# A change to a kernel

A Trainium2 kernel in Tile for eight cores. Each change is traced through the code before it is run; then its result is given, and at the end why.

## The reference

~~~python
import math
import jax, jax.numpy as jnp
from jax import lax
import numpy as np
D_MODEL = 1024
BATCH = 1
SEQ = 2048
DEPTH = 1
EXPAND = 2
D_INNER = EXPAND * D_MODEL
D_SB = D_INNER // 2
D_SSD = D_INNER - D_SB
SB_HEAD_DIM = 64
SB_HEADS = D_SB // SB_HEAD_DIM
SB_BLOCK = 128
SSD_HEAD_DIM = 64
SSD_HEADS = D_SSD // SSD_HEAD_DIM
SSD_GROUPS = 2
SSD_STATE = 128
SSD_CHUNK = 128
CONV_W = 4
CONV_DIM = D_SSD + 2 * SSD_GROUPS * SSD_STATE
D_IN_PROJ = 4 * D_SB + D_SSD + CONV_DIM + SSD_HEADS
EPS = 1e-6
kernel_name = "hymba_stickbreaking_ssd_layer"
def rmsnorm(x, w):
    xf = x.astype(jnp.float32)
    y = xf * lax.rsqrt(jnp.mean(xf * xf, axis=-1, keepdims=True) + EPS)
    return (y * w.astype(jnp.float32)).astype(x.dtype)
def causal_depthwise_conv(u, w, b):
    l = u.shape[1]
    up = jnp.pad(u, ((0, 0), (CONV_W - 1, 0), (0, 0)))
    out = b
    for i in range(CONV_W):
        out = out + up[:, i:i + l] * w[i]
    return out
def stick_breaking_attention(q, k, v):
    b, l, h, d = q.shape
    nb = l // SB_BLOCK
    scale = 1.0 / math.sqrt(d)
    qb = q.astype(jnp.float32).reshape(b, nb, SB_BLOCK, h, d).transpose(1, 0, 2, 3, 4)
    kf = k.astype(jnp.float32)
    vf = v.astype(jnp.float32)
    key_pos = jnp.arange(l)
    def block(args):
        qi, i = args
        z = jnp.einsum('bqhd,bkhd->bhqk', qi, kf) * scale
        q_pos = i * SB_BLOCK + jnp.arange(SB_BLOCK)
        mask = key_pos[None, :] < q_pos[:, None]
        log_keep = jnp.where(mask, jax.nn.log_sigmoid(-z), 0.0)
        rest = lax.cumsum(log_keep, axis=3, reverse=True) - log_keep
        w = jnp.where(mask, jnp.exp(jax.nn.log_sigmoid(z) + rest), 0.0)
        return jnp.einsum('bhqk,bkhd->bqhd', w, vf)
    o = lax.map(block, (qb, jnp.arange(nb)))
    return o.transpose(1, 0, 2, 3, 4).reshape(b, l, h, d)
def ssd_chunked(xh, dt, a, Bm, Cm):
    b, l, h, p = xh.shape
    g, n = Bm.shape[2], Bm.shape[3]
    hpg = h // g
    c = l // SSD_CHUNK
    Q = SSD_CHUNK
    x = (xh.astype(jnp.float32) * dt[..., None]).reshape(b, c, Q, g, hpg, p)
    dA = (dt * a).reshape(b, c, Q, g, hpg).transpose(0, 1, 3, 4, 2)
    Bc = Bm.astype(jnp.float32).reshape(b, c, Q, g, n)
    Cc = Cm.astype(jnp.float32).reshape(b, c, Q, g, n)
    a_cs = jnp.cumsum(dA, axis=-1)
    seg = a_cs[..., :, None] - a_cs[..., None, :]
    tri = jnp.tril(jnp.ones((Q, Q), dtype=bool))
    Lmat = jnp.exp(jnp.where(tri, seg, -jnp.inf))
    cb = jnp.einsum('bctgn,bcsgn->bcgts', Cc, Bc)
    wts = cb[:, :, :, None] * Lmat
    y_diag = jnp.einsum('bcgkts,bcsgkp->bctgkp', wts, x)
    decay_to_end = jnp.exp(a_cs[..., -1:] - a_cs)
    states = jnp.einsum('bcsgn,bcgks,bcsgkp->bcgkpn', Bc, decay_to_end, x)
    chunk_decay = jnp.exp(a_cs[..., -1])
    def step(carry, inp):
        st, dec = inp
        return carry * dec[..., None, None] + st, carry
    init = jnp.zeros((b, g, hpg, p, n), jnp.float32)
    _, states_in = lax.scan(step, init, (jnp.moveaxis(states, 1, 0), jnp.moveaxis(chunk_decay, 1, 0)))
    states_in = jnp.moveaxis(states_in, 0, 1)
    y_off = jnp.einsum('bctgn,bcgkpn,bcgkt->bctgkp', Cc, states_in, jnp.exp(a_cs))
    return (y_diag + y_off).reshape(b, l, h, p)
def hybrid_layer(x, norm_w, w_in, q_norm_w, k_norm_w, conv_w, conv_b, dt_bias,
                 A_log, D_skip, sb_norm_w, ssd_norm_w, w_out):
    b, l, _ = x.shape
    hn = rmsnorm(x, norm_w)
    proj = hn @ w_in
    i1 = D_SB; i2 = 2 * D_SB; i3 = 3 * D_SB; i4 = 4 * D_SB
    i5 = i4 + D_SSD; i6 = i5 + CONV_DIM
    q, k, v, z_sb, z_ssd, xBC, dt_raw = jnp.split(proj, [i1, i2, i3, i4, i5, i6], axis=-1)
    q = rmsnorm(q.reshape(b, l, SB_HEADS, SB_HEAD_DIM), q_norm_w)
    k = rmsnorm(k.reshape(b, l, SB_HEADS, SB_HEAD_DIM), k_norm_w)
    v = v.reshape(b, l, SB_HEADS, SB_HEAD_DIM)
    o_sb = stick_breaking_attention(q, k, v).reshape(b, l, D_SB).astype(x.dtype)
    y_sb = rmsnorm(o_sb * jax.nn.silu(z_sb), sb_norm_w)
    xBC = jax.nn.silu(causal_depthwise_conv(xBC, conv_w, conv_b))
    xs, Bm, Cm = jnp.split(xBC, [D_SSD, D_SSD + SSD_GROUPS * SSD_STATE], axis=-1)
    xs = xs.reshape(b, l, SSD_HEADS, SSD_HEAD_DIM)
    dt = jax.nn.softplus(dt_raw.astype(jnp.float32) + dt_bias.astype(jnp.float32))
    a = -jnp.exp(A_log.astype(jnp.float32))
    y = ssd_chunked(xs, dt, a,
                    Bm.reshape(b, l, SSD_GROUPS, SSD_STATE),
                    Cm.reshape(b, l, SSD_GROUPS, SSD_STATE))
    y = y + D_skip.astype(jnp.float32)[:, None] * xs.astype(jnp.float32)
    y = y.reshape(b, l, D_SSD).astype(x.dtype)
    y_ssd = rmsnorm(y * jax.nn.silu(z_ssd), ssd_norm_w)
    mixed = jnp.concatenate([y_sb, y_ssd], axis=-1)
    return x + mixed @ w_out
def setup_float32(seed: int = 0) -> dict:
    key = jax.random.key(0)
    ks = jax.random.split(key, 14)
    f32 = jnp.float32
    x = jax.random.normal(ks[0], (BATCH, SEQ, D_MODEL), f32)
    norm_w = 1.0 + 0.02 * jax.random.normal(ks[1], (DEPTH, D_MODEL), f32)
    w_in = jax.random.normal(ks[2], (DEPTH, D_MODEL, D_IN_PROJ), f32) * D_MODEL ** -0.5
    q_norm_w = 1.0 + 0.02 * jax.random.normal(ks[3], (DEPTH, SB_HEAD_DIM), f32)
    k_norm_w = 1.0 + 0.02 * jax.random.normal(ks[4], (DEPTH, SB_HEAD_DIM), f32)
    conv_w = jax.random.normal(ks[5], (DEPTH, CONV_W, CONV_DIM), f32) * CONV_W ** -0.5
    conv_b = 0.01 * jax.random.normal(ks[6], (DEPTH, CONV_DIM), f32)
    u = jax.random.uniform(ks[7], (DEPTH, SSD_HEADS), f32)
    dt0 = jnp.exp(u * (math.log(0.1) - math.log(0.001)) + math.log(0.001))
    dt_bias = dt0 + jnp.log(-jnp.expm1(-dt0))
    A_log = jnp.log(jax.random.uniform(ks[8], (DEPTH, SSD_HEADS), f32, minval=1.0, maxval=16.0))
    D_skip = 1.0 + 0.02 * jax.random.normal(ks[9], (DEPTH, SSD_HEADS), f32)
    sb_norm_w = 1.0 + 0.02 * jax.random.normal(ks[10], (DEPTH, D_SB), f32)
    ssd_norm_w = 1.0 + 0.02 * jax.random.normal(ks[11], (DEPTH, D_SSD), f32)
    w_out = jax.random.normal(ks[12], (DEPTH, D_INNER, D_MODEL), f32) * D_INNER ** -0.5
    return {"x": x, "norm_w": norm_w, "w_in": w_in, "q_norm_w": q_norm_w,
            "k_norm_w": k_norm_w, "conv_w": conv_w, "conv_b": conv_b,
            "dt_bias": dt_bias, "A_log": A_log, "D_skip": D_skip,
            "sb_norm_w": sb_norm_w, "ssd_norm_w": ssd_norm_w, "w_out": w_out}
def reference_float32(x, norm_w, w_in, q_norm_w, k_norm_w, conv_w, conv_b, dt_bias,
              A_log, D_skip, sb_norm_w, ssd_norm_w, w_out):
    for layer in range(DEPTH):
        x = hybrid_layer(x, norm_w[layer], w_in[layer], q_norm_w[layer], k_norm_w[layer],
                         conv_w[layer], conv_b[layer], dt_bias[layer], A_log[layer],
                         D_skip[layer], sb_norm_w[layer], ssd_norm_w[layer], w_out[layer])
    return x
_drawn_inputs = setup_float32
def setup_float32(seed=0):
    import zlib
    import numpy as np
    out = dict(_drawn_inputs(seed))
    spreads = {}
    factors = {'q_norm_w': 8.0,
     'k_norm_w': 8.0,
     'conv_b': 7.279,
     'D_skip': 7.032,
     'sb_norm_w': 5.843,
     'ssd_norm_w': 5.686}
    for name, (base, spread) in spreads.items():
        noise = np.random.default_rng([zlib.crc32(name.encode()), seed]).standard_normal(out[name].shape)
        drawn = base * np.exp(spread * noise) if base else spread * noise
        out[name] = __import__('jax').numpy.asarray(drawn.astype(out[name].dtype))
    for name, factor in factors.items():
        out[name] = (out[name] * factor).astype(out[name].dtype)
    return out
def setup_inputs():
    return {k: jnp.asarray(v).astype(jnp.bfloat16) for k, v in setup_float32(0).items()}
def reference(**inputs):
    out = reference_float32(**{k: v.astype(jnp.float32) for k, v in inputs.items()})
    return jax.tree.map(lambda v: v.astype(jnp.bfloat16), out)
~~~

## The kernel

This version passes the check below. Parts that the changes do not touch are left out, as marked.

~~~python
from concourse import bass, mybir
F32 = mybir.dt.float32
BF = mybir.dt.bfloat16
AF = mybir.ActivationFunctionType
ALU = mybir.AluOpType
AX = mybir.AxisListType
EPS = 1e-6
NEG = -29952.0
def input_shard_spec():
    return {}
def hi16(ap):
    names = " ".join("abcd"[i] for i in range(len(ap.shape) - 2))
    v = ap.bitcast(BF)
    return v.rearrange(f"p {names} (f two) -> p {names} f two", two=2)[..., 1]
def kernel(tc, ins, outs):
# ... lines 16 to 26 left out
    with es, nc.allow_non_contiguous_dma(reason="small parameter loads"):
        cst = es.enter_context(tc.tile_pool(name="cst", bufs=1))
        per = es.enter_context(tc.tile_pool(name="per", bufs=1))
        ps = es.enter_context(tc.tile_pool(name="ps", bufs=1, space=PS))
        early = ExitStack()
        spp = early.enter_context(tc.tile_pool(name="spp", bufs=1))
        def mmt(name, dt=F32, tag="mm", bufs=2):
            return ps.tile([128, 512 if dt == F32 else 1024], dt, name=name, tag=tag, bufs=bufs)
        st = per.tile([128, 2, 2, 1024], BF, name="st", tag="st", bufs=1)
        xo = st[:, 0]
        nc.sync.dma_start(out=xo[:, 0, :], in_=x[0, bass.ds(pid * 128, 128), :])
        nc.scalar.dma_start(out=xo[:, 1, :], in_=x[0, bass.ds(pid_act * 128 + 1024, 128), :])
        xr = per.tile([128, 2, 1024], BF, name="xr")
        ident = cst.tile([128, 128], BF, name="ident")
        nc.gpsimd.memset(ident[:], 0.0)
        nc.gpsimd.affine_select(out=ident[:], in_=ident[:], compare_op=ALU.not_equal, fill=1.0, base=0, pattern=[[-1, 128]], channel_multiplier=1)
        mhalf = cst.tile([128, 8], F32, name="mhalf")
        nc.vector.memset(mhalf[:], -0.5)
        nw = cst.tile([128, 8], BF, name="nw")
        nc.sync.dma_start(out=nw[:], in_=ins["norm_w"][0, :].rearrange("(k p) -> p k", p=128))
        W1 = per.tile([128, 8, 386], BF, name="W1", tag="W1", bufs=1)
        W2 = per.tile([128, 8, 256], BF, name="W2", tag="W2", bufs=1)
        W3 = per.tile([128, 8, 384], BF, name="W3", tag="W3", bufs=1)
        grp = pid // 4
        def wload(dst, off):
            n = dst.shape[2]
            return nc.sync.dma_start(out=dst, in_=w_in[0, :, bass.ds(off, n)].rearrange("(k p) c -> p k c", p=128))
        for s in range(3):
            wload(W1[:, :, s * 128:(s + 1) * 128], pid * 128 + s * 1024)
        wload(W1[:, :, 384:386], pid * 2 + 6656)
        qkw = cst.tile([128, 2], BF, name="qkw")
        hp = cst.tile([128, 3, 2], BF, name="hp")
        cw = cst.tile([128, 3, 5], BF, name="cw")
        onw = cst.tile([128, 16], BF, name="onw")
        def rsq(dst, src, scale, n):
            nc.gpsimd.tensor_scalar(out=dst, in0=src, scalar1=scale, scalar2=EPS, op0=ALU.mult, op1=ALU.add)
            nc.gpsimd.tensor_tensor(out=dst, in0=dst, in1=mhalf[:, 0:n], op=ALU.pow)
        def late_loads(behind):
            ld = []
            for h in range(2):
                ld.append(nc.sync.dma_start(out=qkw[h * 64:h * 64 + 64, 0:1], in_=ins["q_norm_w"][0, :].rearrange("(p o) -> p o", o=1)))
                ld.append(nc.sync.dma_start(out=qkw[h * 64:h * 64 + 64, 1:2], in_=ins["k_norm_w"][0, :].rearrange("(p o) -> p o", o=1)))
            for i, nm in enumerate(("dt_bias", "A_log", "D_skip")):
                ld.append(nc.sync.dma_start(out=hp[:, i, :], in_=ins[nm][0:1, bass.ds(pid * 2, 2)].to_broadcast([128, 2])))
            ld.append(wload(W3[:, :, 0:128], pid * 128 + 5120))
            ld.append(wload(W3[:, :, 128:256], grp * 128 + 6144))
            ld.append(wload(W3[:, :, 256:384], grp * 128 + 6400))
            for i, off in enumerate((pid * 128, grp * 128 + 1024, grp * 128 + 1280)):
                ld.append(nc.sync.dma_start(out=cw[:, i, 0:4], in_=ins["conv_w"][0, :, bass.ds(off, 128)].rearrange("w p -> p w")))
                ld.append(nc.sync.dma_start(out=cw[:, i, 4:5], in_=ins["conv_b"][0, bass.ds(off, 128)].rearrange("(p o) -> p o", o=1)))
            for s in range(2):
                ld.append(wload(W2[:, :, s * 128:(s + 1) * 128], pid * 128 + (3 + s) * 1024))
            for Q in range(4):
                ld.append(nc.sync.dma_start(out=xr[64 * (Q % 2):64 * (Q % 2) + 64, Q // 2, :], in_=x[0, bass.ds(pid * 64 + Q * 512, 64), :]))
            ld.append(nc.sync.dma_start(out=onw[:, 0:8], in_=ins["sb_norm_w"][0, :].rearrange("(k p) -> p k", p=128)))
            ld.append(nc.sync.dma_start(out=onw[:, 8:16], in_=ins["ssd_norm_w"][0, :].rearrange("(k p) -> p k", p=128)))
            for i in ld:
                tc.add_manual_dep(i.ins, behind.ins.name, mybir.DependencyInfo(mybir.DependencyClass.Sync, mybir.DependencyReason.DATA), reason="behind the all-gather")
        hT = [per.tile([128, 8, 8, 128], BF, name=f"hT{p}", tag="big", bufs=2) for p in range(2)]
        hown = [st[:, 1, p, :].rearrange("p (k t) -> p k t", k=8) for p in range(2)]
        for p in range(2):
            ssx = cst.tile([128, 1], F32, name=f"ssx{p}")
            hn = spp.tile([128, 1024], BF, name="hn", tag="hn", bufs=2)
            nc.scalar.activation(hn[:], xo[:, p, :], AF.Square, accum_out=ssx[:])
            rx = cst.tile([128, 1], F32, name=f"rx{p}")
            rsq(rx[:], ssx[:], 1.0 / 1024, 1)
            nc.vector.tensor_scalar(out=hn[:], in0=xo[:, p, :], scalar1=rx[:], scalar2=None, op0=ALU.mult)
            tpp = mmt("tpx", BF)
            for k in range(8):
                nc.tensor.transpose(tpp[:, k * 128:(k + 1) * 128], hn[:, k * 128:(k + 1) * 128], ident[:])
            hw = nc.vector.tensor_tensor(out=hown[p], in0=tpp[:].rearrange("p (k t) -> p k t", k=8),
                                         in1=nw[:].unsqueeze(2).to_broadcast([128, 8, 128]), op=ALU.mult)
            with tc.collective(replica_groups=groups, shared_outs=[hT[p][:]], sems=1) as cc:
                (rs,) = cc.sems
                inc = cc.remote_dma_broadcast_einops(hT[p][:].rearrange("p r k t -> p r (k t)"), st[:, 1, p, :], remote_sem=rs, repeat="R p f -> S p R f")
                cc.wait_inc(rs, inc, acquire=[hT[p][:]])
        def h_tile(T, k):
            return hT[T // 8][:, T % 8, k, :]
        late_loads(hw)
        ones = cst.tile([128, 128], BF, name="ones")
        nc.vector.memset(ones[:], 1.0)
        nones = cst.tile([128, 128], BF, name="nones")
        nc.vector.memset(nones[:], -1.0)
        ntri = cst.tile([128, 128], BF, name="ntri")
        nc.gpsimd.affine_select(out=ntri[:], in_=nones[:], compare_op=ALU.is_gt, fill=0.0, base=0, pattern=[[-1, 128]], channel_multiplier=1)
        zero = cst.tile([128, 128], BF, name="zero")
        nc.vector.memset(zero[:], 0.0)
        sbmask = cst.tile([128, 128], BF, name="sbmask")
        nc.gpsimd.affine_select(out=sbmask[:], in_=zero[:], compare_op=ALU.is_gt, fill=NEG, base=0, pattern=[[1, 128]], channel_multiplier=-1)
        sdmask = cst.tile([128, 128], BF, name="sdmask")
        nc.gpsimd.affine_select(out=sdmask[:], in_=zero[:], compare_op=ALU.is_ge, fill=NEG, base=0, pattern=[[1, 128]], channel_multiplier=-1)
        onesf = cst.tile([128, 128], F32, name="onesf")
        nc.vector.memset(onesf[:], 1.0)
        triuf = cst.tile([128, 128], F32, name="triuf")
        nc.gpsimd.affine_select(out=triuf[:], in_=onesf[:], compare_op=ALU.is_ge, fill=0.0, base=0, pattern=[[1, 128]], channel_multiplier=-1)
        triu = cst.tile([128, 128], BF, name="triu")
        nc.vector.tensor_copy(triu[:], triuf[:])
        qz = [per.tile([128, 2048], BF, name=f"qz{h}") for h in range(2)]
        for h in range(2):
            nc.vector.memset(qz[h][64 - 64 * h:128 - 64 * h, :], 0.0)
        kT = per.tile([128, 2048], BF, name="kT")
        v = per.tile([128, 16, 128], BF, name="v")
        dtr = per.tile([128, 16, 2], F32, name="dtr")
        wqk = cst.tile([128, 1], F32, name="wqk")
        nc.vector.tensor_scalar(out=wqk[:], in0=qkw[:, 0:1], scalar1=qkw[:, 1:2], scalar2=0.125, op0=ALU.mult, op1=ALU.mult)
        def proj_qkv(T):
# ... lines 133 to 149 stand in the diff
            nc.tensor.transpose(tq[:, 128:256], qf[:, 128:256], ident[:])
            sl = slice(T * 128, T * 128 + 128)
            for h in range(2):
# ... lines 153 to 158 stand in the diff
            for J in range(Q + 1):
                for h in range(2):
                    if J == Q:
                        Et[Q, J, h] = per.tile([128, 1280], BF, name=f"E{Q}{J}{h}")[:]
                    elif Q == 3:
                        Et[Q, J, h] = e3[:, 2 * J + h, :]
                    else:
                        Et[Q, J, h] = per.tile([128, 2048], BF, name=f"E{Q}{J}{h}")[:]
        DOFF = [0, 512, 896, 1152]
        def evw(Q, J, h, b):
            if J == Q:
# ... lines 170 to 270 stand in the diff
            r = nc.scalar.activation(*a, **kw)
            after(r, last_sp[0])
            return r
        def gates(Q):
            z4 = zh[:, 4 * Q:4 * Q + 4, :]
            th = lat.tile([128, 4, 256], BF, name="th", tag="th", bufs=2)
            actx(th[:], z4, AF.Tanh)
            nc.vector.scalar_tensor_tensor(out=z4, in0=th[:], scalar=1.0, in1=z4, op0=ALU.add, op1=ALU.mult)
        grecv = [[lat.tile([128, 8, 2, 64], BF, name=f"gr{i}{p}") for p in range(2)] for i in range(2)]
        def exchange(i, Q, gsend):
            dst = grecv[i][Q // 2][:, :, Q % 2, :]
            with tc.collective(replica_groups=groups, shared_outs=[dst], sems=1) as cc:
                (rs,) = cc.sems
                inc = cc.remote_dma_broadcast_einops(dst, gsend[:], remote_sem=rs, rearrange="R p S f -> S p R f")
                cc.wait_inc(rs, inc, acquire=[dst])
        def send4(i, g, Q):
            tp = mmt("tg", BF, tag="tp", bufs=1)
            for a in range(4):
                nc.tensor.transpose(tp[:, a * 128:(a + 1) * 128], g[:, a, :], ident[:])
            gsend = lat.tile([128, 8, 64], BF, name="gs", tag="gs", bufs=3)
            nc.vector.tensor_copy(gsend[:].rearrange("p a b -> p (a b)"), tp[:, 0:512])
            exchange(i, Q, gsend)
        def attn_B(Q):
            acc = lat.tile([128, 4, 2, 64], F32, name="oacc", tag="oacc", bufs=2)
            if Q > 0:
                Gq = cst.tile([128, 6, 2, 4], F32, name=f"G{Q}")
                actx(Gq[:, 0:2 * Q].rearrange("p a b c -> p (a b c)"), G[Q][:, 0:2 * Q, :].rearrange("p a b -> p (a b)"), AF.Exp, scale=-1.0)
            for J in range(Q, -1, -1):
                for h in range(2):
                    E = Et[Q, J, h]
                    actx(E, E, AF.Exp)
                for half in ([(0, 1, 2, 3)] if J == Q else [(2, 3), (0, 1)]):
                    o = mmt("o", tag="z0", bufs=2)
                    ov = o[:].rearrange("p (i h d) -> p i h d", i=4, h=2)
                    for i in range(4):
                        for h in range(2):
                            bs = [b for b in half if J < Q or b <= i]
                            for n, b in enumerate(bs):
                                e, off = evw(Q, J, h, b)
                                nc.tensor.matmul(ov[:, i, h, :], lhsT=e[:, i * 128 - off:i * 128 - off + 128], rhs=v[:, 4 * J + b, 64 * h:64 * h + 64],
                                                 start=(n == 0), stop=(n == len(bs) - 1))
                    if J == Q:
                        nc.vector.tensor_copy(acc[:], ov)
                    else:
                        tmp = lat.tile([128, 4, 2, 64], F32, name="otmp", tag="otmp", bufs=2)
                        gb = Gq[:, 2 * J + half[0] // 2, :, :].rearrange("p h i -> p i h").unsqueeze(3).to_broadcast([128, 4, 2, 64])
                        nc.vector.tensor_tensor(out=tmp[:], in0=ov, in1=gb, op=ALU.mult)
                        nc.gpsimd.tensor_tensor(out=acc[:], in0=acc[:], in1=tmp[:], op=ALU.add)
            g = lat.tile([128, 4, 128], BF, name="gsb", tag="g", bufs=2)
            nc.vector.tensor_tensor(out=g[:], in0=acc[:].rearrange("p i h d -> p i (h d)"), in1=zh[:, 4 * Q:4 * Q + 4, 0:128], op=ALU.mult)
            send4(0, g, Q)
        ab = cst.tile([128, 2], F32, name="ab")
        dtb = dts[:].rearrange("p (a b) -> p a b", b=2)
        dA = lat.tile([128, 16, 2], F32, name="dA")
        dAh = lat.tile([128, 32], BF, name="dAh")
        dAl = lat.tile([128, 32], BF, name="dAl")
        acs = lat.tile([128, 32], F32, name="acs")
        ea = lat.tile([128, 16, 2], F32, name="ea")
        de = lat.tile([128, 16, 2], F32, name="de")
        dec = lat.tile([128, 16, 2], F32, name="dec")
        diagD = cst.tile([128, 128], BF, name="diagD")
        state = lat.tile([128, 128], F32, name="state")
        fl = lambda t: t[:].rearrange("p a b -> p (a b)")
        def ssd_setup():
            actx(ab[:], hp[:, 1, :], AF.Exp)
            nab = cst.tile([128, 2], F32, name="nab")
            nc.vector.tensor_scalar(out=nab[:], in0=ab[:], scalar1=-1.0, scalar2=None, op0=ALU.mult)
            nc.vector.tensor_tensor(out=dA[:], in0=dtb, in1=nab[:].unsqueeze(1).to_broadcast([128, 16, 2]), op=ALU.mult)
            nc.vector.tensor_copy(dAh[:], fl(dA))
            nc.vector.tensor_tensor(out=dAl[:], in0=fl(dA), in1=dAh[:], op=ALU.subtract)
            a1 = mmt("a1", tag="cs", bufs=1)
            nc.tensor.matmul(a1[:, 0:32], lhsT=triuf[:], rhs=fl(dA), start=True, stop=True)
            a2 = mmt("a2")
            nc.tensor.matmul(a2[:, 0:32], lhsT=onesf[:], rhs=fl(dA), start=True, stop=True)
            nc.vector.tensor_copy(acs[:], a1[:, 0:32])
            dd = lat.tile([128, 32], F32, name="dd")
            nc.vector.tensor_tensor(out=dd[:], in0=a2[:, 0:32], in1=acs[:], op=ALU.subtract)
            actx(fl(de), dd[:], AF.Exp)
            actx(fl(ea), acs[:], AF.Exp)
            actx(fl(dec), a2[:, 0:32], AF.Exp)
            for h in range(2):
                hsl = slice(64 * h, 64 * h + 64)
                nc.vector.tensor_scalar(out=diagD[:, hsl], in0=ident[:, hsl], scalar1=hp[:, 2, h:h + 1], scalar2=None, op0=ALU.mult)
            nc.vector.memset(state[:], 0.0)
        def ssd4(c0):
            yd = mmt("yd", tag="z1", bufs=2)
            yo = mmt("yo", tag="z1", bufs=2)
            for c2 in (c0, c0 + 2):
                ar = mmt("ar")
                for a in range(4):
                    ch = c2 * 2 + a
                    sl = ar[:, a * 128:(a + 1) * 128]
                    nc.tensor.matmul(sl, lhsT=dAh[:, ch:ch + 1].to_broadcast([128, 128]), rhs=triu[:], start=True, stop=False)
                    nc.tensor.matmul(sl, lhsT=dAl[:, ch:ch + 1].to_broadcast([128, 128]), rhs=triu[:], start=False, stop=False)
                    nc.tensor.matmul(sl, lhsT=ident[:], rhs=sdmask[:], start=False, stop=True)
                seg = lat.tile([128, 4, 128], F32, name="seg", tag="seg", bufs=1)
                nc.vector.tensor_tensor(out=seg[:], in0=ar[:].rearrange("p (a t) -> p a t", a=4), in1=acs[:, c2 * 2:c2 * 2 + 4].unsqueeze(2).to_broadcast([128, 4, 128]), op=ALU.subtract)
                L = lat.tile([128, 2, 2, 128], BF, name="L", tag="L", bufs=2)
                actx(L[:].rearrange("p c h t -> p (c h t)"), seg[:].rearrange("p a t -> p (a t)"), AF.Exp)
                cb = mmt("cb")
                for a in range(2):
                    cs = slice((c2 + a) * 128, (c2 + a) * 128 + 128)
                    nc.tensor.matmul(cb[:, a * 128:a * 128 + 128], lhsT=xbc[1][:, cs], rhs=xbc[2][:, cs], start=True, stop=True)
                wt = lat.tile([128, 2, 2, 128], BF, name="wt", tag="wt", bufs=2)
                nc.vector.tensor_tensor(out=wt[:], in0=cb[:, 0:256].rearrange("p (c t) -> p c t", c=2).unsqueeze(2).to_broadcast([128, 2, 2, 128]), in1=L[:], op=ALU.mult)
                for a in range(2):
                    c = c2 + a
                    ci = c - c0
                    cs = slice(c * 128, c * 128 + 128)
                    tp = mmt("tx", BF, tag="tp", bufs=1)
                    nc.tensor.transpose(tp[:, 0:128], xbc[0][:, cs], ident[:])
                    nc.tensor.transpose(tp[:, 128:256], xbc[1][:, cs], ident[:])
                    xdt = lat.tile([128, 2, 64], BF, name="xdt", tag="xdt", bufs=2)
                    nc.vector.tensor_tensor(out=xdt[:], in0=tp[:, 0:128].rearrange("p (h d) -> p h d", h=2), in1=dtb[:, c, :].unsqueeze(2).to_broadcast([128, 2, 64]), op=ALU.mult)
                    bt = lat.tile([128, 128], BF, name="bt", tag="bt", bufs=2)
                    nc.scalar.copy(bt[:], tp[:, 128:256])
                    xde = lat.tile([128, 2, 64], BF, name="xde", tag="xde", bufs=2)
                    nc.gpsimd.tensor_tensor(out=xde[:], in0=xdt[:], in1=de[:, c, :].unsqueeze(2).to_broadcast([128, 2, 64]), op=ALU.mult)
                    y = yd[:, ci * 128:ci * 128 + 128]
                    nc.tensor.matmul(y, lhsT=xbc[0][:, cs], rhs=diagD[:], start=True, stop=True)
                    for h in range(2):
                        nc.tensor.matmul(y[:, 64 * h:64 * h + 64], lhsT=wt[:, a, h, :], rhs=xdt[:, h, :], start=False, stop=True, skip_group_check=True)
                    stb = lat.tile([128, 128], BF, name="stb", tag="stb", bufs=2)
                    nc.scalar.copy(stb[:], state[:])
                    nc.tensor.matmul(yo[:, ci * 128:ci * 128 + 128], lhsT=xbc[2][:, cs], rhs=stb[:], start=True, stop=True)
                    if c < 15:
                        st = mmt("st")
                        nc.tensor.matmul(st[:, 0:128], lhsT=bt[:], rhs=xde[:].rearrange("p h d -> p (h d)"), start=True, stop=True)
                        for h in range(2):
                            hsl = slice(64 * h, 64 * h + 64)
                            nc.vector.scalar_tensor_tensor(out=state[:, hsl], in0=state[:, hsl], scalar=dec[:, c, h:h + 1], in1=st[:, hsl], op0=ALU.mult, op1=ALU.add)
            y1 = lat.tile([128, 8, 64], F32, name="y1", tag="f2", bufs=1)
            nc.vector.tensor_tensor(out=y1[:], in0=yo[:].rearrange("p (a d) -> p a d", d=64), in1=ea[:, c0:c0 + 4, :].rearrange("p a b -> p (a b)").unsqueeze(2).to_broadcast([128, 8, 64]), op=ALU.mult)
            y1f = y1[:].rearrange("p a d -> p (a d)")
            nc.vector.tensor_tensor(out=y1f, in0=yd[:], in1=y1f, op=ALU.add)
            g = lat.tile([128, 4, 128], BF, name="gssd", tag="g", bufs=2)
            nc.vector.tensor_tensor(out=g[:], in0=y1[:].rearrange("p (a h) d -> p a (h d)", h=2), in1=zh[:, c0:c0 + 4, 128:256], op=ALU.mult)
            send4(1, g, c0 // 4)
        wo = [None, None]
        def load_wo():
            for i in range(2):
                wo[i] = per.tile([128, 8, 1024], BF, name=f"wo{i}", tag="big", bufs=2)
# ... lines 413 to 415 left out
            for m in range(16):
                w = wo[m // 8][:, m % 8, :]
                nc.vector.tensor_scalar(out=w, in0=w, scalar1=onw[:, m:m + 1], scalar2=None, op0=ALU.mult)
        def rnorm(i, p):
            sq = lat.tile([128, 8, 2, 64], BF, name="sqg", tag="sqg", bufs=1)
            nc.vector.tensor_tensor(out=sq[:], in0=grecv[i][p][:], in1=grecv[i][p][:], op=ALU.mult)
            sp = mmt("ssg", tag="cs", bufs=1)
            for s in range(8):
                nc.tensor.matmul(sp[:, 0:1], lhsT=sq[:, s, :, :], rhs=ones[:, 0:1], start=(s == 0), stop=(s == 7))
            ss = cst.tile([128, 1], F32, name=f"ss{i}{p}")
            nc.vector.tensor_copy(ss[:], sp[:, 0:1])
            r = cst.tile([128, 1], F32, name=f"r{i}{p}")
            rsq(r[:], ss[:], 1.0 / 1024, 1)
            return r
        def rnorm_q(Q):
            p, q = divmod(Q, 2)
            hs = slice(64 * q, 64 * q + 64)
            sq = lat.tile([128, 8, 64], BF, name="sqq", tag="sqg", bufs=1)
            nc.vector.tensor_tensor(out=sq[:], in0=grecv[0][p][:, :, q, :], in1=grecv[0][p][:, :, q, :], op=ALU.mult)
            sp = mmt("ssg", tag="cs", bufs=1)
            for s in range(8):
                nc.tensor.matmul(sp[hs, 0:1], lhsT=sq[:, s, :], rhs=ones[:, 0:1], start=(s == 0), stop=(s == 7))
            r = cst.tile([128, 1], F32, name=f"rq{Q}")
            nc.vector.tensor_copy(r[hs, :], sp[hs, 0:1])
            nc.gpsimd.tensor_scalar(out=r[hs, :], in0=r[hs, :], scalar1=1.0 / 1024, scalar2=EPS, op0=ALU.mult, op1=ALU.add)
            nc.gpsimd.tensor_tensor(out=r[hs, :], in0=r[hs, :], in1=mhalf[hs, 0:1], op=ALU.pow)
            return r
        def share(ob, Q0, nq, ns):
            q0 = Q0 % 2
            ofull = per.tile([128, 8, 1024], BF, name="ofull", tag="e3", bufs=1) if Q0 not in shared else shared[Q0]
# ... lines 446 to 448 left out
            with tc.collective(replica_groups=groups, shared_outs=[dst], sems=1) as cc:
                (rs,) = cc.sems
                inc = cc.remote_dma_broadcast_einops(dst, ob[P, ns], remote_sem=rs, repeat="R p f -> S p R f")
# ... lines 452 to 458 left out
        def half_ssd(p):
            r = rnorm(1, p)
            t = per.tile([128, 1024], F32, name=f"ot{p}", tag=f"W{3 - p}", bufs=1)
            for ns in NS:
                op = mmt("op", tag="z1", bufs=2)
                for s in range(8):
                    nc.tensor.matmul(op[:], lhsT=grecv[1][p][:, s, :, :], rhs=wo[1][:, s, ns], start=(s == 0), stop=(s == 7))
                nc.vector.scalar_tensor_tensor(out=t[:, ns], in0=op[:], scalar=r[:], in1=xr[:, p, ns], op0=ALU.mult, op1=ALU.add)
            return t
        def half_sb(p, t):
            r = rnorm(0, p)
            ob = obs[:, p, :]
            for ns in NS:
                op = mmt("op", tag="z1", bufs=2)
                for s in range(8):
                    nc.tensor.matmul(op[:], lhsT=grecv[0][p][:, s, :, :], rhs=wo[0][:, s, ns], start=(s == 0), stop=(s == 7))
                nc.vector.scalar_tensor_tensor(out=ob[:, ns], in0=op[:], scalar=r[:], in1=t[:, ns], op0=ALU.mult, op1=ALU.add)
            share(ob, 2 * p, 2, slice(0, 1024))
        def half_sb_q(Q, t, ob):
# ... lines 478 to 480 left out
            for ns in NS:
                op = mmt("op", tag="z1", bufs=2)
                for s in range(8):
                    nc.tensor.matmul(op[hs, :], lhsT=grecv[0][p][:, s, q, :], rhs=wo[0][:, s, ns], start=(s == 0), stop=(s == 7))
                nc.vector.scalar_tensor_tensor(out=ob[hs, ns], in0=op[hs, :], scalar=r[hs, :], in1=t[hs, ns], op0=ALU.mult, op1=ALU.add)
                share(ob, Q, 1, ns)
        for i in range(3):
            last_silu = actx(xbc[i][:], xbc[i][:], AF.Silu)
        last_sp[0] = last_silu
# ... lines 490 to 503 left out
        obs = per.tile([128, 2, 1024], BF, name="obs", tag="W1", bufs=1)
# ... lines 505 to 509 left out
~~~

## The check

Each version is built for the chip and then run in the instruction-level simulator with its race detector on. The run must end, and the outputs must be finite and agree with the reference within bounds. A version can fail by a data race, a semaphore race, a deadlock, NaN or inf, wrong values, a read of memory that it has not written, or a refusal by the build. The simulator fills memory that was never written with NaN and refuses most reads of bytes that still belong to an earlier tile. Tile gives a tile its slot at its first write; tiles of one tag take their slots in the order in which the code first writes them, while other ready work may be reordered; a deadlock over slots is found when the kernel is built. The race detector takes semaphore waits and drains, with what follows from them, as order. Queue order serves between TensorE's matmuls and transposes, except in the row-tile case below; on another engine it does not order a compute instruction's write after an earlier compute instruction's read, whatever the distance. It also counts as data races, when nothing orders them, two engines on one PSUM bank and 32-partition quadrant, reads included; two matmuls from different row tiles of one tiling mode into one bank and quadrant; and two Pool instructions in which different Q7 cores both read or both write the same 16 partitions, the cores being counted from each operand's start partition. A wait on an engine's compute instruction covers its earlier compute instructions. Most reads of SBUF or PSUM bytes last written under another tensor's name are refused, padding included.

## Change 1, to the kernel above

~~~diff
--- before.py
+++ after.py
@@ -133,17 +133,21 @@
             acc = mmt("pqkv")
             for k in range(8):
                 nc.tensor.matmul(acc[:, 0:386], lhsT=h_tile(T, k), rhs=W1[:, k, :], start=(k == 0), stop=(k == 7))
+            raw = spp.tile([128, 4, 64], F32, name="raw", tag="raw", bufs=3)
+            rf = raw[:].rearrange("p a b -> p (a b)")
+            nc.scalar.copy(rf, acc[:, 0:256])
+            nc.scalar.copy(v[:, T, :], acc[:, 256:384])
+            nc.vector.tensor_tensor(out=dtr[:, T, :], in0=acc[:, 384:386], in1=hp[:, 0, :], op=ALU.add)
             sq = spp.tile([128, 4, 64], F32, name="sq", tag="sq", bufs=2)
-            nc.scalar.activation(sq[:].rearrange("p a b -> p (a b)"), acc[:, 0:256], AF.Square)
+            nc.scalar.activation(sq[:].rearrange("p a b -> p (a b)"), rf, AF.Square)
             ss = cst.tile([128, 4], F32, name="ssq", tag="ssq", bufs=4)
             nc.vector.tensor_reduce(ss[:], sq[:], axis=AX.X, op=ALU.add)
             rq = cst.tile([128, 4], F32, name="rq", tag="rq", bufs=4)
             rsq(rq[:], ss[:], 1.0 / 64, 4)
-            qn = spp.tile([128, 4, 64], BF, name="qn", tag="qn", bufs=2)
-            nc.vector.tensor_tensor(out=qn[:], in0=acc[:, 0:256].rearrange("p (a b) -> p a b", a=4),
-                                    in1=rq[:].unsqueeze(2).to_broadcast([128, 4, 64]), op=ALU.mult)
-            nc.scalar.copy(v[:, T, :], acc[:, 256:384])
-            nc.vector.tensor_tensor(out=dtr[:, T, :], in0=acc[:, 384:386], in1=hp[:, 0, :], op=ALU.add)
+            qn = spp.tile([128, 4, 64], BF, name="qn", tag="qn", bufs=3)
+            nc.vector.tensor_tensor(out=qn[:], in0=raw[:], in1=rq[:].unsqueeze(2).to_broadcast([128, 4, 64]), op=ALU.mult)
+            return qn
+        def turn_qk(T, qn):
             tq = mmt("tq", BF, tag="tp", bufs=1)
             qf = qn[:].rearrange("p a b -> p (a b)")
             nc.tensor.transpose(tq[:, 0:128], qf[:, 0:128], ident[:])
@@ -153,6 +157,37 @@
                 hs = slice(64 * h, 64 * h + 64)
                 nc.vector.tensor_scalar(out=qz[h][hs, sl], in0=tq[hs, 0:128], scalar1=wqk[hs, :], scalar2=None, op0=ALU.mult)
             nc.scalar.copy(kT[:, sl], tq[:, 128:256])
+        xbc = [per.tile([128, 2048], BF, name=f"xbc{i}") for i in range(3)]
+        cwf = cst.tile([128, 3, 5], F32, name="cwf")
+        nc.vector.tensor_copy(cwf[:], cw[:])
+        dgs = {}
+        U = {}
+        def proj_xbc(i, q4):
+            if q4 == 0:
+                dgs[i] = spp.tile([128, 4, 128], BF, name="dg", tag="dg", bufs=2)
+                for t in range(4):
+                    nc.vector.tensor_scalar(out=dgs[i][:, t, :], in0=ident[:], scalar1=cwf[:, i, t:t + 1], scalar2=None, op0=ALU.mult)
+            acc = mmt("pc")
+            for k in range(8):
+                nc.tensor.matmul(acc[:], lhsT=W3[:, k, i * 128:(i + 1) * 128], rhs=hT[q4 // 2][:, 4 * (q4 % 2):4 * (q4 % 2) + 4, k, :], start=(k == 0), stop=(k == 7))
+            u = spp.tile([128, 516], BF, name="U", tag="U", bufs=3)
+            if q4 == 0:
+                nc.vector.memset(u[:, 0:3], 0.0)
+            else:
+                nc.vector.tensor_copy(u[:, 0:3], U[i, q4 - 1][:, 512:515])
+            nc.scalar.copy(u[:, 3:515], acc[:])
+            U[i, q4] = u
+        def conv(i, q4):
+            cv = mmt("cv")
+            for t in range(4):
+                nc.tensor.matmul(cv[:], lhsT=dgs[i][:, t, :], rhs=U[i, q4][:, t:t + 512], start=(t == 0), stop=(t == 3))
+            nc.scalar.activation(xbc[i][:, 512 * q4:512 * q4 + 512], cv[:], AF.Identity, bias=cwf[:, i, 4:5])
+        zh = per.tile([128, 16, 256], BF, name="zh", tag="st", bufs=1)
+        def proj_z(T):
+            acc = mmt("pz")
+            for k in range(8):
+                nc.tensor.matmul(acc[:, 0:256], lhsT=h_tile(T, k), rhs=W2[:, k, :], start=(k == 0), stop=(k == 7))
+            nc.vector.tensor_scalar(out=zh[:, T, :], in0=acc[:, 0:256], scalar1=0.5, scalar2=None, op0=ALU.mult)
         Et = {}
         e3 = per.tile([128, 6, 2048], BF, name="e3", tag="e3", bufs=1)
         for Q in range(4):
@@ -170,101 +205,136 @@
                 return Et[Q, J, h][:, DOFF[b]:DOFF[b] + 512 - 128 * b], 128 * b
             return Et[Q, J, h][:, 512 * b:512 * b + 512], 0
         last_sp = [None]
-        def block(Q, j, h, off, S):
-            n = 512 - off
-            z = mmt("z", tag=f"z{h}", bufs=2)
-            nc.tensor.matmul(z[:, 0:n], lhsT=kT[:, j * 128:(j + 1) * 128], rhs=qz[h][:, Q * 512 + off:Q * 512 + 512], start=True, stop=True)
-            if j >= 4 * Q:
-                nc.tensor.matmul(z[:, 0:128], lhsT=ident[:], rhs=sbmask[:], start=False, stop=True, skip_group_check=True)
-            last_sp[0] = nc.scalar.activation(S, z[:, 0:n], AF.Softplus)
-            return z
-        def tri(z, S, n):
-            nc.tensor.matmul(z[:, 0:n], lhsT=ntri[:], rhs=hi16(S), start=False, stop=True, skip_group_check=True)
-        def later(z, Y):
-            nc.tensor.matmul(z, lhsT=nones[:], rhs=hi16(Y), start=False, stop=True, skip_group_check=True)
-        def attn_diag(Q, h):
-            S = spp.tile([128, 1280], F32, name="S", tag="S", bufs=5)
-            Y = None
-            for b in (3, 2, 1, 0):
-                n = 512 - 128 * b
-                Sb = S[:, DOFF[b]:DOFF[b] + n]
-                z = block(Q, 4 * Q + b, h, 128 * b, Sb)
-                tri(z, Sb, n)
-                if b < 3:
-                    later(z[:, 128:n], Y)
-                nc.vector.tensor_tensor(out=evw(Q, Q, h, b)[0], in0=z[:, 0:n], in1=Sb, op=ALU.subtract)
-                if b == 3:
-                    Y = Sb
-                elif b > 0 or Q > 0:
-                    Y2 = spp.tile([128, 512], F32, name="Y", tag="Y", bufs=4)
-                    nc.gpsimd.tensor_copy(Y2[:, 0:128], Sb[:, 0:128])
-                    nc.gpsimd.tensor_tensor(out=Y2[:, 128:n], in0=Y, in1=Sb[:, 128:n], op=ALU.add)
-                    Y = Y2[:, 0:n]
-            return Y
-        def attn_pair(Q, J, h):
-            S = spp.tile([128, 1280], F32, name="S", tag="S", bufs=5)
-            Sb = [S[:, 512 * b:512 * b + 512] for b in range(2)]
-            z1 = block(Q, 2 * J + 1, h, 0, Sb[1])
-            z0 = block(Q, 2 * J, h, 0, Sb[0])
-            tri(z1, Sb[1], 512)
-            nc.vector.tensor_tensor(out=evw(Q, J // 2, h, 2 * (J % 2) + 1)[0], in0=z1[:], in1=Sb[1], op=ALU.subtract)
-            tri(z0, Sb[0], 512)
-            later(z0[:], Sb[1])
-            nc.vector.tensor_tensor(out=evw(Q, J // 2, h, 2 * (J % 2))[0], in0=z0[:], in1=Sb[0], op=ALU.subtract)
-            if J == 0:
-                return None
-            Y2 = spp.tile([128, 512], F32, name="Y", tag="Y", bufs=4)
-            nc.gpsimd.tensor_tensor(out=Y2[:], in0=Sb[0], in1=Sb[1], op=ALU.add)
-            return Y2[:]
         G = {}
-        def attn_A(Q):
-            if Q > 0:
+        Yd = {}
+        class Step:
+            def __init__(self, u, Q, j1, h):
+                self.u, self.Q, self.j1, self.h = u, Q, j1, h
+                self.diag = j1 >= 4 * Q
+                self.offs = [max(0, 128 * (j - 4 * Q)) for j in (j1, j1 - 1)]
+            def first(self):
+                S = spp.tile([128, 1024], F32, name="S", tag="S", bufs=5)
+                self.z, self.S = [], []
+                at = 0
+                Q, h = self.Q, self.h
+                for a in range(2):
+                    j, off = self.j1 - a, self.offs[a]
+                    n = 512 - off
+                    z = mmt("z", tag=f"z{self.u % 2}", bufs=2)
+                    nc.tensor.matmul(z[:, 0:n], lhsT=kT[:, j * 128:(j + 1) * 128], rhs=qz[h][:, Q * 512 + off:Q * 512 + 512], start=True, stop=True)
+                    if self.diag:
+                        nc.tensor.matmul(z[:, 0:128], lhsT=ident[:], rhs=sbmask[:], start=False, stop=True, skip_group_check=True)
+                    last_sp[0] = nc.scalar.activation(S[:, at:at + n], z[:, 0:n], AF.Softplus)
+                    self.z.append(z)
+                    self.S.append(S[:, at:at + n])
+                    at += n
+                self.Y = [None, self.S[0]]
+                if self.diag:
+                    last = self.j1 % 4 == 1
+                    if last:
+                        self.Y[0] = Yd[Q, h]
+                        self.Y[1] = self.grow(Yd[Q, h], self.S[0])
+                    if not last or Q > 0:
+                        Yd[Q, h] = self.grow(self.Y[1], self.S[1])
+                elif self.j1 > 1:
+                    Y = spp.tile([128, 512], F32, name="Y", tag="Y", bufs=5)
+                    nc.gpsimd.tensor_tensor(out=Y[:], in0=self.S[0], in1=self.S[1], op=ALU.add)
+                    Yd[Q, h] = Y[:]
+            def grow(self, Y, S):
+                n = S.shape[1]
+                Y2 = spp.tile([128, 512], F32, name="Y", tag="Y", bufs=5)
+                nc.gpsimd.tensor_copy(Y2[:, 0:128], S[:, 0:128])
+                nc.gpsimd.tensor_tensor(out=Y2[:, 128:n], in0=Y, in1=S[:, 128:n], op=ALU.add)
+                return Y2[:, 0:n]
+            def second(self):
+                for a in range(2):
+                    z, S, Y = self.z[a], self.S[a], self.Y[a]
+                    n = S.shape[1]
+                    nc.tensor.matmul(z[:, 0:n], lhsT=ntri[:], rhs=hi16(S), start=False, stop=True, skip_group_check=True)
+                    if Y is not None:
+                        nc.tensor.matmul(z[:, n - Y.shape[1]:n], lhsT=nones[:], rhs=hi16(Y), start=False, stop=True, skip_group_check=True)
+                    j = self.j1 - a
+                    nc.vector.tensor_tensor(out=evw(self.Q, j // 4, self.h, j % 4)[0], in0=z[:, 0:n], in1=S, op=ALU.subtract)
+        def carry(Q, J, Ys):
+            cs = mmt("cs", tag="cs", bufs=1)
+            for h in range(2):
+                for i in range(4):
+                    nc.tensor.matmul(cs[:, h * 4 + i:h * 4 + i + 1], lhsT=hi16(Ys[h][:, i * 128:(i + 1) * 128]), rhs=ones[:, 0:1], start=True, stop=True)
+            if J == 2 * Q:
                 G[Q] = cst.tile([128, 6, 8], F32, name=f"R{Q}")
-            for J in range(2 * Q, -1, -1):
-                Ys = [attn_diag(Q, h) if J == 2 * Q else attn_pair(Q, J, h) for h in range(2)]
-                if J > 0:
-                    cs = mmt("cs", tag="cs", bufs=1)
+                nc.vector.tensor_copy(G[Q][:, J - 1, :], cs[:, 0:8])
+            else:
+                nc.vector.tensor_tensor(out=G[Q][:, J - 1, :], in0=cs[:, 0:8], in1=G[Q][:, J, :], op=ALU.add)
+        dts = per.tile([128, 32], F32, name="dts")
+        waiting = []
+        def qkv_piece(T):
+            waiting.append((T, proj_qkv(T)))
+            if len(waiting) > 2:
+                turn_qk(*waiting.pop(0))
+        conv_wait = []
+        def xbc_piece(i, q4):
+            proj_xbc(i, q4)
+            conv_wait.append((i, q4))
+        fill = [(1.7, lambda T=T: qkv_piece(T), T) for T in range(4, 8)]
+        xb = [(i, q4) for i in range(3) for q4 in range(4)]
+        def add_xbc(n):
+            for _ in range(n):
+                i, q4 = xb.pop(0)
+                fill.append((2.1, lambda i=i, q4=q4: xbc_piece(i, q4), None))
+                if conv_lag:
+                    ci = conv_lag.pop(0)
+                    fill.append((1.05, lambda ci=ci: conv(*ci), None))
+                conv_lag.append((i, q4))
+        conv_lag = []
+        for T in range(8, 16):
+            fill.append((1.7, lambda T=T: qkv_piece(T), T))
+            add_xbc(1)
+        add_xbc(4)
+        fill.append((1.05, lambda: conv(*conv_lag[0]), None))
+        for T in range(16):
+            fill.append((1.06, lambda T=T: proj_z(T), None))
+        def need_tiles(T1):
+            while any(f[2] is not None and f[2] <= T1 for f in fill):
+                fill.pop(0)[1]()
+            while waiting and waiting[0][0] <= T1:
+                turn_qk(*waiting.pop(0))
+        NSTEP = 1.9
+        with tc.manual_schedule(engines={mybir.EngineType.PE}):
+            for T in range(4):
+                qkv_piece(T)
+            steps = []
+            u = 0
+            for Q in range(4):
+                for j1 in range(4 * Q + 3, 0, -2):
                     for h in range(2):
-                        for i in range(4):
-                            nc.tensor.matmul(cs[:, h * 4 + i:h * 4 + i + 1], lhsT=hi16(Ys[h][:, i * 128:(i + 1) * 128]), rhs=ones[:, 0:1], start=True, stop=True)
-                    if J == 2 * Q:
-                        nc.vector.tensor_copy(G[Q][:, J - 1, :], cs[:, 0:8])
-                    else:
-                        nc.vector.tensor_tensor(out=G[Q][:, J - 1, :], in0=cs[:, 0:8], in1=G[Q][:, J, :], op=ALU.add)
-        for Q in range(4):
-            for T in range(4 * Q, 4 * Q + 4):
-                proj_qkv(T)
-            attn_A(Q)
-        dts = per.tile([128, 32], F32, name="dts")
-        last_sp[0] = nc.scalar.activation(dts[:], dtr[:].rearrange("p a b -> p (a b)"), AF.Softplus)
-        xbc = [per.tile([128, 2048], BF, name=f"xbc{i}") for i in range(3)]
-        cwf = cst.tile([128, 3, 5], F32, name="cwf")
-        nc.vector.tensor_copy(cwf[:], cw[:])
-        def proj_conv(i):
-            U = per.tile([128, 2051], BF, name="U", tag="W1", bufs=1)
-            nc.gpsimd.memset(U[:, 0:3], 0.0)
-            dg = spp.tile([128, 4, 128], BF, name="dg", tag="dg", bufs=2)
-            for t in range(4):
-                nc.vector.tensor_scalar(out=dg[:, t, :], in0=ident[:], scalar1=cwf[:, i, t:t + 1], scalar2=None, op0=ALU.mult)
-            for q4 in range(4):
-                acc = mmt("pc")
-                for k in range(8):
-                    nc.tensor.matmul(acc[:], lhsT=W3[:, k, i * 128:(i + 1) * 128], rhs=hT[q4 // 2][:, 4 * (q4 % 2):4 * (q4 % 2) + 4, k, :], start=(k == 0), stop=(k == 7))
-                nc.scalar.copy(U[:, 3 + 512 * q4:3 + 512 * q4 + 512], acc[:])
-                cv = mmt("cv")
-                for t in range(4):
-                    nc.tensor.matmul(cv[:], lhsT=dg[:, t, :], rhs=U[:, 512 * q4 + t:512 * q4 + t + 512], start=(t == 0), stop=(t == 3))
-                nc.scalar.activation(xbc[i][:, 512 * q4:512 * q4 + 512], cv[:], AF.Identity, bias=cwf[:, i, 4:5])
-        for i in range(3):
-            proj_conv(i)
-        zh = per.tile([128, 16, 256], BF, name="zh", tag="st", bufs=1)
-        def proj_z(T):
-            acc = mmt("pz")
-            for k in range(8):
-                nc.tensor.matmul(acc[:, 0:256], lhsT=h_tile(T, k), rhs=W2[:, k, :], start=(k == 0), stop=(k == 7))
-            nc.vector.tensor_scalar(out=zh[:, T, :], in0=acc[:, 0:256], scalar1=0.5, scalar2=None, op0=ALU.mult)
-        for T in range(16):
-            proj_z(T)
+                        steps.append(Step(u, Q, j1, h))
+                        u += 1
+            need_tiles(3)
+            steps[0].first()
+            credit = 0.0
+            pend = []
+            for u, st_ in enumerate(steps):
+                credit += NSTEP
+                while fill and credit > 0:
+                    c, f, _ = fill.pop(0)
+                    f()
+                    credit -= c
+                if u + 1 < len(steps):
+                    nx = steps[u + 1]
+                    if nx.Q != st_.Q:
+                        need_tiles(4 * nx.Q + 3)
+                        if nx.Q == 3:
+                            last_sp[0] = nc.scalar.activation(dts[:], dtr[:].rearrange("p a b -> p (a b)"), AF.Softplus)
+                    nx.first()
+                st_.second()
+                for c in pend:
+                    carry(*c)
+                pend = []
+                Q, J = st_.Q, st_.j1 // 2
+                if st_.h == 1 and 0 < J <= 2 * Q:
+                    pend.append((Q, J, [Yd[Q, 0], Yd[Q, 1]]))
+            for c, f, _ in fill:
+                f()
         early.close()
         lat = es.enter_context(tc.tile_pool(name="lat", bufs=1, reuse_waits="tile"))
         def actx(*a, **kw):
~~~

### Trace

1. Hunks in order.
 - `proj_qkv`: new `raw` (spp, F32, 3 slots); `acc` is copied out at once; `qn` goes to 3 slots and is returned. The transposes become `turn_qk` (tag "tp").
 - `xbc`, `cwf`, `zh` and `proj_z` move up. `proj_conv` splits into `proj_xbc` and `conv`, and `U` becomes 516-wide pieces in spp, 3 slots.
 - `attn_diag`/`attn_pair` become `Step.first`/`second`: tags z0/z1 by `u % 2`, S 1024 wide, Y 5 slots, shared dict `Yd`.
 - `carry` (tag "cs") is deferred through `pend`; `fill` interleaves projections; PE is under `manual_schedule`.

2. Space. Growth in spp: raw 3072, qn 512, U 3×1056 = 3168, Y 2048, S −5120; net +3680 bytes.
 - spp: hn 4096 + raw 3072 + sq 2048 + qn 1536 + dg 2048 + U 3168 + S 20480 + Y 10240 = 46688.
 - per: st 8192, xr 4096, W1 6176, W2 4096, W3 6144, hT 32768, qz 8192, kT 4096, v 4096, dtr 128, e3 24576, diagonal E 8×2560 = 20480, other E 6×4096 = 24576, dts 128, xbc 12288; sum 160032.
 - cst from printed lines: about 5536.
 - Total 212256. The Trainium skill gives about 208 KiB usable on trn2. It fits by about 600 bytes, if the omitted lines add no new name. Close, but it holds on the printed lines. PSUM is mm 2 + tp 1 + z0 2 + z1 2 + cs 1 = 8 banks.

3. qkv pipeline. `qkv_piece(0..2)`: `waiting` reaches 3, then `turn_qk(0)` runs. At T=3 `qn` needs a fourth tile, and tile 0 was turned by then. Three live tiles fit three slots. `raw` is last read by the `qn` multiply. Is every kT/qz tile ready before its block? `need_tiles(4 * nx.Q + 3)` drains `fill` and then `waiting` up to that T before `nx.first()`; for Q=3 it reaches T=15, so `dtr` is complete before the `dts` Softplus. Closed.

4. xbc pieces. `u[:, 3:515]` holds 512 columns; the next piece copies `[:, 512:515]`, the last three. `conv` reads `t:t+512`, up to column 514, so column 515 is never read. The order is xbc(0,0), xbc(0,1), conv(0,0), and so on: two `U` live, three slots. `dgs[1]` is written before conv(0,3), two live, two slots; `dgs[2]` comes after conv(0,3). The loop in `add_xbc` runs 8 + 4 = 12 times and `conv_lag` ends as [(2,3)], which the last lambda uses. Closed.

5. z and S slots. Iteration u writes first(u+1) on the other tag, then second(u). first(u+2) needs both banks of step u, which the two DVE subtracts in second(u) release, and the matmuls of second(u) precede it on PE. S: two or three steps live of five. Can Y deadlock? Diagonal tiles for Q=1 are u0: a; u1: b; u2: c, d; u3: e, f. Tile f waits for a slot; a is last read in second(u2). PE first issues the z matmuls of first(u3), which need no Y, and then second(u2). Pool waits, PE does not. No cycle.

6. Step arithmetic. Diagonal j1=4Q+3: offsets 384 and 256, n = 128 and 256; `Y[1]` = S0, 128 wide, lands on z[:,128:256]. `Yd` becomes 256 wide. j1=4Q+1: n = 384 and 512, at most 896 columns of S; `Y[0]` 256 lands on z[:,128:384], `Y[1]` 384 lands on z[:,128:512]. Then `Yd` is the full 512-wide diagonal sum D. An off-diagonal pair has `Y` = [None, S0], as the removed `later(z0[:], Sb[1])` had. Closed.

7. `carry`. J = j1//2: the first diagonal step gives 2Q+1 and is excluded; the second gives 2Q; pairs give 2Q−1 and down. The indices match the old loop. Which Y does it receive? The arguments are taken at `pend.append((Q, J, [Yd[Q, 0], Yd[Q, 1]]))`, at the end of iteration u with `st_.h == 1`. But `nx.first()` ran earlier in the same iteration, and nx is (Q, j1−2, h=0).
 - Q=1, u on (j1=5, h=1): nx = (j1=3, h=0) is not diagonal and `self.j1 > 1`, so `Yd[Q, h] = Y[:]` replaces `Yd[1,0]` with the sum over key blocks 3 and 2.
 - Only then is the list built. Head 0 gets P (pair J=1) instead of D; head 1 still gets D.
 - J=1: nx has j1=1, which makes no Y, so that list is right, but it is added to the wrong G[1][:,1,0:4].
 - Q=3: each J from 6 down to 2 is wrong for head 0; J=1 is right.
 Deferring the `carry` call to the next iteration does not cause this; the capture after `nx.first()` does. The memory is owned and ordered: the list names a real 512-wide tile, and Tile sees the read. So this is neither a race nor a stale read, only another operand.

8. Does the wrong G reach the output? `attn_B` multiplies each off-diagonal group by exp(−G). With `q_norm_w` and `k_norm_w` scaled by 8, z has a spread near 64·8·8·0.125/8 = 64, so softplus averages tens per key.
 - For most queries D is huge and P is huge, and both weights are near 0. No difference there.
 - Query 512Q has every key of its diagonal group masked: D is about 0, the true weight of the nearest pair is 1. The kernel uses exp(−P) with P summed over 256 unmasked keys, which is 0. That query's head-0 output drops to about zero. Query 512Q+1 does the same about half the time, and so on.
 - This holds for Q = 1, 2, 3 and for head 0 on each of eight cores: half of the 16 heads on rows 512, 1024, 1536 and a few neighbours. After `y_sb` is normalised and scaled by about 5.8, these rows err on the order of their own size.

9. Remaining places. `zh` (tag "st") takes its slot after the broadcasts from `st` are done, through Tile's dependencies. `Yd` for Q=0 makes no carry, and G[0] is not read. New PSUM readers are ScalarE and VectorE only; the Pool work in `grow` has SBUF operands. `cwf`, `dg` and `U` are written in full over what is read.

10. Weighing. The fault certain on every schedule is step 7: head 0's carry takes the next pair's sum. It gives finite wrong values on a few rows with large errors; the doubt is whether the bounds notice so few rows. Next is the tight SBUF total, which closes on the printed lines. The forecast is wrong values.

Verdict before the run: it gives wrong values (chance of passing: 14 in 100).

### Result

The version gave wrong values.

~~~text
AssertionError: relative error 3.104097e-02 > 2e-2
assert 0.031040965215073203 < 0.02
~~~

## Trying a fix

Step 7 found this fault, and step 8 its reach: the relative error of 3.104097e-02 against 2e-2 fits finite damage on few rows. Both heads' sums must be taken before `nx.first()` replaces `Yd[Q, 0]`; the delayed `carry` can stay.

~~~diff
--- before.py
+++ after.py
@@ -316,4 +316,5 @@
             for u, st_ in enumerate(steps):
                 credit += NSTEP
+                ys = [Yd.get((st_.Q, hh)) for hh in range(2)]
                 while fill and credit > 0:
                     c, f, _ = fill.pop(0)
@@ -333,5 +334,5 @@
                 Q, J = st_.Q, st_.j1 // 2
                 if st_.h == 1 and 0 < J <= 2 * Q:
-                    pend.append((Q, J, [Yd[Q, 0], Yd[Q, 1]]))
+                    pend.append((Q, J, ys))
             for c, f, _ in fill:
                 f()
~~~

At the top of the iteration with h = 1, both entries belong to the current step pair, so every carry gets matching heads. Head 0's diagonal sum now lives until the carry after the next `second()`. Tag Y then holds at most five live tiles: the pair's tile for head 1 can take a slot freed by the preceding `second()`. Space is unchanged. The remaining risk is a second numeric error hidden behind this one. Chance of passing: 88 in 100.

The patched version passed the check.

The patched version passed, which bears out the fault and the patch together; it was not run on a chip. The patch cures the fault: the list is now taken before `nx.first()`, so both heads' sums belong to one step pair. It gives up nothing of the change, since `pend` still delays `carry` to the next iteration. The try's count of five Y tiles holds for the slots, but not for the tiles still needed in the order of the code: at the `first()` of (j1=4Q+1, h=1), for Q above 0, six tiles are written or about to be written with reads still to come. The sixth waits until the following `second()` has read the oldest, as step 5 found. The two edited lines form one repair. Keeping each sum on its `Step` would serve as well.

## Why change 1 failed

The rule that decides the case is Python's evaluation order, read from the code: `[Yd[Q, 0], Yd[Q, 1]]` holds whatever the entries name when the list is built, and a delayed use does not alter it. Before the change, `attn_A` built `Ys` from the return values of `attn_diag` or `attn_pair` for one J and used it before the next J began. The built program itself holds the wrong operand, so a chip would compute the same wrong weights.

The trace in hindsight. The forecast was right; step 7 decided it by running the iteration at j1=5, h=1 by hand. The result settles step 10's doubt "whether the bounds notice so few rows": they do. The version built and ran, so the tiles fit, as step 2 concluded from the printed lines; the exact total was not shown. The pass of the patched version agrees with step 5, which found no cycle over the Y slots. Step 8's estimate of which queries lose head 0 was not run separately.

To carry over. When a loop is software-pipelined so that the next step's first half runs before the current step's results are collected, check every shared entry or variable the collection reads for an overwrite by that next step, with real indices for each case that shares it, here both heads.
